# Two-layer attention and convolution trunk with dense and expert feed-forward blocks

A Trainium2 kernel in raw Bass, and a series of changes to it. Each change is traced through the code, then its result is given.

The kernel runs two layers, each an attention and depthwise-convolution front; a dense feed-forward follows the first and a routed expert feed-forward the second. `sp` streams weight slots into the six-deep `raw` ring, ACT writes their high part with `high`, DVE the remainder with `low`, and PE multiplies from the three-deep `w_part` rings. The semaphores `landed`, `w_high_done`, `w_low_done` and `w_used` count these steps slot by slot. The convolution is shared: DVE handles channel groups 0 and 1, ACT writes tap products for groups 2 and 3 into four `products` buffers, and Pool adds them into `cacc`. Order between engines, and between dependent steps on ACT, DVE or Pool, comes from semaphore waits.

## The inputs

The reference program's inputs, by name, type and shape:

~~~text
x: float32 [1, 256, 1024]
attn_norm_g: float32 [2, 1024]
w_in: float32 [2, 1024, 1792]
q_norm_g: float32 [2, 64]
k_norm_g: float32 [2, 64]
sinks: float32 [2, 8]
conv_w: float32 [2, 31, 512]
conv_b: float32 [2, 512]
conv_ln_g: float32 [2, 512]
conv_ln_b: float32 [2, 512]
w_out: float32 [2, 1024, 1024]
ffn_norm_g: float32 [2, 1024]
dense_w_gate: float32 [1, 1024, 2816]
dense_w_up: float32 [1, 1024, 2816]
dense_w_down: float32 [1, 2816, 1024]
w_router: float32 [1, 1024, 8]
moe_w_gate: float32 [1, 8, 1024, 3584]
moe_w_up: float32 [1, 8, 1024, 3584]
moe_w_down: float32 [1, 8, 3584, 1024]
~~~

## The kernel

This version passes the check below. Parts that the changes do not touch are left out, as marked.

~~~python
from contextlib import ExitStack
import concourse.bass as bass
from concourse import mybir
F32 = mybir.dt.float32
F32R = mybir.dt.float32r
I32 = mybir.dt.int32
ALU = mybir.AluOpType
ACT = mybir.ActivationFunctionType
AX = mybir.AxisListType
P = 128
WINDOW = 128
RAW_RING = 6
PART_RING = 3
SLOT = 2048
TERMS = ((0, 0), (0, 1), (1, 0))
def hybrid_trunk(nc, x, attn_norm_g, w_in, q_norm_g, k_norm_g, sinks, conv_w, conv_b, conv_ln_g,
                 conv_ln_b, w_out, ffn_norm_g, dense_w_gate, dense_w_up, dense_w_down,
                 w_router, moe_w_gate, moe_w_up, moe_w_down, out):
    _, S, D = x.shape
    L, _, IN_W = w_in.shape
    HD = q_norm_g.shape[1]
    NH = sinks.shape[1]
    TAPS, CW = conv_w.shape[1], conv_w.shape[2]
    AW = NH * HD
    KVW = (IN_W - AW - 2 * CW) // 2
    NKV = KVW // HD
    DFF = dense_w_gate.shape[2]
    NE, EFF = moe_w_gate.shape[1], moe_w_gate.shape[3]
    NB = S // P
    KC = D // P
    CC = CW // P
    HP = NH // 2
    PAD = TAPS - 1
    EPS = 1e-6
    NPRM = TAPS + 3
    assert NB == 2 and KC == 8 and CC == 4 and HD == 64 and NKV == 2 and NH == 8 and L == 2
    FRONT_SLOTS = 11
    DG = DFF // 256
    EG = EFF // 512
    S_FRONT = [0, FRONT_SLOTS + 3 * DG]
    S_DENSE = FRONT_SLOTS
    S_MOE = S_FRONT[1] + FRONT_SLOTS
    PAIR = 6 * 2 * EG
    S_OVER = S_MOE + NE * EG * 6
    OVER = 6 * EG
    def at(i, per, const):
        return const if i is None else i * per + const
    with ExitStack() as ctx:
        def sb(name, shape, dt=F32):
            return ctx.enter_context(nc.sbuf_tensor(name, shape, dt))
        def sem(name):
            return ctx.enter_context(nc.semaphore(name))
# ... lines 53 to 60 left out
        hpad = sb("hpad", [P, CC, PAD + S])
        cacc = sb("cacc", [P, CC, S])
        v_sb = sb("v_sb", [P, NB, KVW])
        sc0 = sb("sc0", [P, NH, P + 1])
        work_a = sb("work_a", [P, 3072])
        work_b = sb("work_b", [P, NH * (2 * P + 1)])
        warm = sb("warm", [P, 2])
        ndist = sb("ndist", [P, 2 * P])
        ident = sb("ident", [P, P])
        ones = sb("ones", [P, P])
        mean_w = sb("mean_w", [P, P])
        tri = sb("tri", [P, P])
        pcol = sb("pcol", [P, L, CC, NPRM])
# ... lines 74 to 109 left out
        ps = ctx.enter_context(nc.psum_tensor("ps", [P, 8, 512], F32))
        MAX_OVER = (2 * S) // (P + 1)
        y_dram = nc.dram_tensor("y_slots", ((NE + MAX_OVER) * P, D), F32, kind="Internal").ap()
        zero_r = sb("zero_r", [P, P], F32R)
        CONST_LOADS = 16 * 11
        DVE_CONSTS = 5
        GATHER_AT = 3
# ... lines 117 to 129 left out
        HEAD_COLS = L * CC * NPRM
# ... lines 131 to 228 left out
        VAL, GATE = AW + 2 * KVW, AW + 2 * KVW + CW
        def passes_in_all(eng):
            eng.wait_ge(over_ready, 1)
            return eng.value_load(before_i[0:1, NE:NE + 1], min_val=0, max_val=MAX_OVER)
        def overflow_passes(eng, n_passes, one_pass):
            with eng.If(n_passes > 0):
                with eng.Fori(0, NE) as e:
                    over = eng.value_load(over_i[0:1, bass.ds(e, 1)], min_val=0, max_val=1)
                    with eng.If(over > 0):
                        m = eng.value_load(before_i[0:1, bass.ds(e, 1)], min_val=0, max_val=MAX_OVER - 1)
                        one_pass(e, m)
                eng.sem_inc(passes_ended, 1)
# ... lines 241 to 248 left out
        def _(sp):
# ... lines 250 to 255 left out
            def front(l):
                b = S_FRONT[l]
                for n, col in enumerate((VAL, GATE, 0)):
                    for j in range(2):
                        load(b + 2 * n + j, w_in_v[l, :, 4 * j:4 * j + 4, col:col + 512], 4)
                    if l == 0 and n == 0:
                        constants()
                load(b + 6, w_in_v[l, :, :, AW:AW + 2 * KVW], 8)
                for j in range(4):
                    load(b + 7 + j, w_out_v[l, :, 2 * j:2 * j + 2, :], 2)
# ... lines 266 to 268 left out
            def dense_down(s, row, i=None):
                load(s, dd_v[:, bass.ds(row, 2), :], 2, i, 6)
# ... lines 271 to 277 left out
            def expert_steps(s, experts, following, i, per):
                groups = [(e, g) for e in experts for g in range(EG)]
                for n, (e, g) in enumerate(groups):
                    after = groups[n + 1] if n + 1 < len(groups) else following
                    if after is not None:
                        gate_up(s + 6 * n, *after, i, per)
                    down(s + 6 * n + (4 if after is not None else 0), e, g, i, per)
            def bcast(ap):
                return ap.partition_broadcast(P)
            def constants():
# ... lines 288 to 290 left out
                for r in range(2):
                    for n, g in enumerate((q_norm_g, k_norm_g)):
                        sp.dma_start(head_rows[n * L:(n + 1) * L, r * HD:(r + 1) * HD], g).then_inc(consts_loaded, 16)
                for l in range(L):
                    sp.dma_start(sink_b[:, l, :], bcast(sinks[l])).then_inc(consts_loaded, 16)
                sp.dma_start(wr[:, :, :], w_router.rearrange("o (k p) e -> p (o k) e", p=P)).then_inc(consts_loaded, 16)
            sp.dma_start(xr[:, 0, :], x_v[:, 0, :]).then_inc(x_loaded[0], 16)
            sp.dma_start(gnorm[:, 0, :], bcast(attn_norm_g[0])).then_inc(gain_loaded[0], 16)
            sp.dma_start(xr[:, 1, :], x_v[:, 1, :]).then_inc(x_loaded[1], 16)
            front(0)
            dense_gate_up(S_DENSE, 0)
# ... lines 302 to 305 left out
            dense_down(S_DENSE + 3 * DG - 1, 2 * (DG - 1))
            sp.wait_ge(h_done, 4)
            sp.dma_start(gnorm[:, 0, :], bcast(attn_norm_g[1])).then_inc(gain_loaded[0], 16)
            front(1)
            gate_up(S_MOE, 0, 0, None, 0)
            def one_pass(e, m):
                gate_up(S_OVER, e, 0, m, OVER)
                expert_steps(S_OVER + 4, (e,), None, m, OVER)
            with sp.Fori(0, NE // 2 - 1) as i:
                expert_steps(S_MOE + 4, (i * 2, i * 2 + 1), (i * 2 + 2, 0), i, PAIR)
            expert_steps(S_MOE + 4 + (NE // 2 - 1) * PAIR, (NE - 2, NE - 1), None, None, 0)
            overflow_passes(sp, passes_in_all(sp), one_pass)
            for t in range(NB):
                sp.wait_ge(combined, 2 * t + 2)
                sp.dma_start(out_v[:, t, :], xr[:, t, :]).then_inc(out_stored, 16)
            sp.wait_ge(out_stored, 16 * NB)
        @block.gpsimd
        def _(pool):
            pool.sem_inc(y_free, 1)
            pool.memset(ident[:, :], 0.0).then_inc(ident_ready, 1)
            pool.wait_ge(ident_ready, 1)
            pool.affine_select(out=ident[:, :], in_=ident[:, :], compare_op=ALU.not_equal, fill=1.0, base=0,
                               pattern=[[-1, P]], channel_multiplier=1).then_inc(ident_ready, 1)
            pool.memset(tri[:, :], 1.0).then_inc(pool_consts, 1)
            pool.memset(tri8[:, :, :], 1.0).then_inc(pool_consts, 1)
            pool.iota(iota_c[:, :].bitcast(I32), pattern=[[1, P]], base=0, channel_multiplier=0).then_inc(pool_consts, 1)
            pool.iota(base_ei[:, :], pattern=[[P, NE]], base=0, channel_multiplier=0).then_inc(pool_consts, 1)
# ... lines 333 to 347 left out
            def conv(l):
                for tap in range(1, TAPS):
                    n = TAPS * l + tap
                    pool.wait_ge(product_done, 2 * (n + 1))
                    if tap > 1:
                        pool.wait_ge(conv_pool, n - 1 - l)
                    pool.tensor_tensor(cacc[:, 2:4, :], cacc[:, 2:4, :], products[tap % 4], ALU.add).then_inc(conv_pool, 1)
                pool.wait_ge(conv_pool, (TAPS - 1) * (l + 1))
                pool.dma_start(gnorm[:, 1, :], ffn_norm_g[l].partition_broadcast(P)).then_inc(gain_loaded[1], 16)
            conv(0)
            pool.wait_ge(cat_low_done, 4)
            pool.memset(cacc[:, :, :], 0.0).then_inc(pool_consts, 1)
            pool.wait_ge(pool_consts, 13)
            for m in range(MAX_OVER):
                pool.dma_start(y_dram[(NE + m) * P:(NE + m + 1) * P, :], cacc[:, :, :].rearrange("p c t -> p (c t)")).then_inc(zeros_stored, 16)
            pool.wait_ge(zeros_stored, 16 * MAX_OVER)
            conv(1)
# ... lines 365 to 370 left out
            with pool.Fori(0, NE) as e:
                store(e)
            overflow_passes(pool, n_passes, lambda e, m: store(m + NE))
            pool.wait_ge(rows_ready, 1)
            pool.wait_ge(w_low_done, n_passes * OVER + S_OVER)
            pool.sem_inc(passes_ended, 1)
            for b in range(NB):
                for r in range(2):
                    pool.indirect_dma_start(out=y_rows[:, 2 * r + b, :], out_offset=None, in_=y_dram[:, :],
                                            in_offset=bass.IndirectOffsetOnAxis(ap=row_i[:, r, b:b + 1], axis=0)
                                            ).then_inc(rows_fetched[2 * r + b], 16)
        @block.scalar
        def _(act):
            def high(s, i=None, per=0):
                act.wait_ge(landed[s % RAW_RING], at(i, per // RAW_RING * 16, 16 * (s // RAW_RING + 1)))
                if s >= PART_RING:
                    act.wait_ge(w_used, at(i, per, s - PART_RING + 1))
                act.activation(w_part[0][:, s % PART_RING, :], raw[:, s % RAW_RING, :], ACT.Copy).then_inc(w_high_done, 1)
            def norm(q, slots, split=True):
                for b in range(NB):
                    if q == 0:
                        act.wait_ge(x_loaded[b], 16)
                    else:
                        act.wait_ge(x_added, 2 * (q - 1) + b + 1)
                    act.activation(h_td[:, b, :], xr[:, b, :], ACT.Square, accum_out=ss[:, q, b:b + 1]).then_inc(sq_done, 1)
                    act.wait_ge(sq_done, 2 * q + b + 1)
                    act.activation(rms[:, q, b:b + 1], ss[:, q, b:b + 1], ACT.Sqrt, scale=1.0 / D, bias=eps_t[:, :]).then_inc(rms_done, 1)
                for j in range(KC // 2):
                    if j % 2 == 0 and j // 2 < len(slots):
# ... lines 400 to 404 left out
                    else:
                        act.activation(hT_plain[:, 2 * j:2 * j + 2, :], src, ACT.Copy).then_inc(hT_plain_done, 1)
            def multiply(l, first, end):
                for tap in range(first, end):
                    if tap > 4:
                        act.wait_ge(conv_pool, (TAPS - 1) * l + tap - 4)
                    for c in range(2, CC):
                        w = pcol[:, l, c, tap:tap + 1]
                        src = hpad[:, c, tap:tap + S]
                        if tap == 0:
                            act.activation(cacc[:, c, :], src, ACT.Identity, scale=w, bias=pcol[:, l, c, TAPS:TAPS + 1]).then_inc(product_done, 1)
                        else:
                            act.activation(products[tap % 4][:, c - 2, :], src, ACT.Copy, scale=w).then_inc(product_done, 1)
            def load_table(function):
                act.activation(warm[:, 0:1], eps_t[:, :], function)
            def front(l):
                b = S_FRONT[l]
                if l == 0:
                    norm(0, (0, 1))
                    high(2)
                else:
# ... lines 426 to 446 left out
                act.wait_ge(qk_ss_done, 2 * l + 2)
                act.activation(qkr[:, :], qkss[:, :], ACT.Sqrt, scale=1.0 / HD, bias=eps_t[:, :]).then_inc(qk_rms_done, 1)
                multiply(l, 8, 10)
                multiply(l, 10, 11)
# ... lines 451 to 453 left out
                multiply(l, 11, 12)
                act.wait_ge(qk_turned, 2 * l + 2)
                act.activation(qT[:, :, :], ps[:, 4:6, :].rearrange("p a (j t) -> p (a j) t", j=2), ACT.Copy, scale=qkg[:, 0, l:l + 1]).then_inc(qkT_done, 1)
                multiply(l, 12, 16)
                high(b + 8)
                multiply(l, 16, 21)
                load_table(ACT.Exp)
                for t in range(NB):
                    if t:
                        multiply(l, 21, 26)
                    act.wait_ge(max_done, NB * l + t + 1)
                    for h in range(NH):
                        act.activation(scores[t][:, h, :], scores[t][:, h, :], ACT.Exp, bias=mx[:, t, h:h + 1],
                                       accum_out=psums[:, t, h:h + 1]).then_inc(exp_done, 1)
                for m in range(3):
                    act.wait_ge(p_turned, 3 * l + m + 1)
                    bank = (4, 0, 2)[m]
                    act.activation(pT[:, m, :, :], ps[:, bank:bank + 2, :].rearrange("p a (h q) -> p (a h) q", h=4), ACT.Copy).then_inc(pT_done, 1)
                    if m == 0:
                        multiply(l, 26, TAPS)
                for t in range(NB):
                    act.wait_ge(pv_done, NB * l + t + 1)
                    act.activation(cat[0][:, 0:HP, t * P:(t + 1) * P], ps[:, 6 + t, :].rearrange("p (j q) -> p j q", j=HP), ACT.Copy).then_inc(cat_high_done, 1)
                high(b + 9)
                load_table(ACT.Sqrt)
                act.wait_ge(ln_step, 2 * l + 1)
                act.activation(ln_sq, cacc[:, :, :], ACT.Square).then_inc(ln_sq_done, 1)
                act.wait_ge(ln_sum, 2 * l + 2)
                act.activation(ln_sd, ps[:, 1, 0:S], ACT.Sqrt, bias=eps_t[:, :]).then_inc(ln_sd_done, 1)
                high(b + 10)
                load_table(ACT.Silu)
                act.wait_ge(ln_step, 2 * l + 2)
                for c in range(CC):
                    act.activation(cacc[:, c, :], cacc[:, c, :], ACT.Silu, scale=pcol[:, l, c, TAPS + 1:TAPS + 2],
                                   bias=pcol[:, l, c, TAPS + 2:TAPS + 3]).then_inc(silu_c, 1)
                    if c % 2:
                        act.wait_ge(silu_c, CC * l + c + 1)
                        act.activation(cat[0][:, CC + c - 1:CC + c + 1, :], cacc[:, c - 1:c + 1, :], ACT.Copy).then_inc(cat_high_done, 1)
                load_table(ACT.Sqrt)
            def gather_high(i, per, e):
                for j in range(2):
                    act.wait_ge(gathered, at(i, 2 * per, 2 * e + j + 1))
                    act.activation(xg[0][:, 4 * j:4 * j + 4, e % 2, :], ps[:, (3, 6)[j], :].rearrange("p (k c) -> p k c", k=4), ACT.Copy).then_inc(xg_high_done, 1)
            def expert_steps(s, n, e, experts, following, i, pers):
                per_s, per_n, per_e = pers
                for k in range(experts * EG):
                    last = k == experts * EG - 1 and not following
                    t = s + 6 * k
                    if not last:
                        high(t + 2, i, per_s)
                    act.wait_ge(act_turned, at(i, per_n, n + k + 1))
                    act.activation(act_part[0][:, k % 2, :], ps[:, 2, :], ACT.Copy).then_inc(act_high_done, 1)
                    if not last:
                        high(t + 3, i, per_s)
                        act.wait_ge(w_used, at(i, per_s, t + 2))
                        act.activation(silu_t, ps[:, 0, :], ACT.Silu).then_inc(silu_done, 1)
                        high(t + 4, i, per_s)
                        high(t + 5, i, per_s)
                        if k % EG == GATHER_AT and (k // EG + 1 < experts or following):
                            gather_high(i, per_e, e + k // EG + 1)
                        high(t + 6, i, per_s)
                        high(t + 7, i, per_s)
                    if k % EG == EG - 1:
                        x_ = e + k // EG
                        act.wait_ge(w_used, at(i, per_s, t + (2 if last else 6)))
                        act.wait_ge(y_free, at(i, per_e, x_ + 1))
                        act.activation(y_sb, ps[:, 4:6, :].rearrange("p a n -> p (a n)"), ACT.Copy).then_inc(y_copied, 1)
# ... lines 521 to 559 left out
            def one_pass(e, m):
# ... lines 561 to 564 left out
                act.wait_ge(w_used, at(m, OVER, S_OVER + 2))
                act.activation(silu_t, ps[:, 0, :], ACT.Silu).then_inc(silu_done, 1)
                high(S_OVER + 4, m, OVER)
                high(S_OVER + 5, m, OVER)
# ... lines 569 to 571 left out
        def _(dve):
            steps = [0]
            def link(ins):
                steps[0] += 1
                ins.then_inc(dve_step, 1)
                dve.wait_ge(dve_step, steps[0])
            def low(s, i=None, per=0):
                dve.wait_ge(w_high_done, at(i, per, s + 1))
                r, q = s % RAW_RING, s % PART_RING
                dve.tensor_tensor(w_part[1][:, q, :], raw[:, r, :], w_part[0][:, q, :], ALU.subtract).then_inc(w_low_done, 1)
            def norm(q, slots, split=True):
                if q > 0:
                    for b in range(NB):
                        if b == 0:
                            dve.wait_ge(block0_projected, q)
                        else:
                            dve.wait_ge(w_used, (S_DENSE, S_FRONT[1], S_MOE)[q - 1])
                        dve.tensor_tensor(xr[:, b, :], xr[:, b, :], ps[:, 4 + 2 * b:6 + 2 * b, :].rearrange("p a n -> p (a n)"), ALU.add).then_inc(x_added, 1)
                for b in range(NB):
                    dve.wait_ge(rms_done, 2 * q + b + 1)
                    link(dve.reciprocal(rstd[:, q, b:b + 1], rms[:, q, b:b + 1]))
                    dve.wait_ge(gain_loaded[q % 2], 16 * (q // 2 + 1))
                    dve.scalar_tensor_tensor(out=h_td[:, b, :], in0=xr[:, b, :], scalar=rstd[:, q, b:b + 1],
                                             in1=gnorm[:, q % 2, :], op0=ALU.mult, op1=ALU.mult).then_inc(h_done, 1)
                if split:
                    for j in range(KC // 2):
                        if q == 0 and j % 2 == 0:
                            low(slots[j // 2])
                        dve.wait_ge(hT_high_done, 4 * q + j + 1)
                        dve.tensor_tensor(hT[1][:, 2 * j:2 * j + 2, :], ps[:, j, :].rearrange("p (k t) -> p k t", k=2),
                                          hT[0][:, 2 * j:2 * j + 2, :], ALU.subtract).then_inc(hT_low_done, 1)
                if q > 0:
                    for slot in slots:
                        low(slot)
            def conv(l, first, end):
                for tap in range(first, end):
                    for c in range(2):
                        n = 2 * (TAPS * l + tap) + c
                        w = pcol[:, l, c, tap:tap + 1]
                        src = hpad[:, c, tap:tap + S]
                        if tap == 0:
                            dve.tensor_scalar(cacc[:, c, :], src, w, pcol[:, l, c, TAPS:TAPS + 1],
                                              ALU.mult, ALU.add).then_inc(conv_dve, 1)
                        else:
                            dve.wait_ge(conv_dve, n - 1)
                            dve.scalar_tensor_tensor(out=cacc[:, c, :], in0=src, scalar=w, in1=cacc[:, c, :],
                                                     op0=ALU.mult, op1=ALU.add).then_inc(conv_dve, 1)
            def bias_and_max(l, t):
                n = P * (t + 1)
                dve.wait_ge(pool_consts, 12)
                dve.wait_ge(scored, NB * l + t + 1)
                banks = ps[:, 0:4, :] if t else ps[:, 6:8, :]
                raw_s = banks.rearrange("p a (h s) -> p (a h) s", s=n)
                for h in range(NH):
                    dve.scalar_tensor_tensor(out=scores[t][:, h, 0:n], in0=ndist[:, 2 * P - n:2 * P], scalar=2.0 ** (-8.0 * (h + 1) / NH),
                                             in1=raw_s[:, head_place(h), :], op0=ALU.mult, op1=ALU.add).then_inc(biased, 1)
                dve.tensor_copy(scores[t][:, :, n], sink_b[:, l, :]).then_inc(biased, 1)
                dve.wait_ge(biased, (NH + 1) * (NB * l + t + 1))
                link(dve.tensor_reduce(mx[:, t, :], scores[t], AX.X, ALU.max))
                dve.tensor_scalar(mx[:, t, :], mx[:, t, :], -1.0, None, ALU.mult).then_inc(max_done, 1)
            def normalise(l, t):
                n = P * (t + 1)
                dve.wait_ge(exp_done, NH * (NB * l + t + 1))
                link(dve.reciprocal(pinv[:, t, :], psums[:, t, :]))
                dve.tensor_tensor(scores[t][:, :, 0:n], scores[t][:, :, 0:n],
                                  pinv[:, t, :].unsqueeze(2).to_broadcast([P, NH, n]), ALU.mult).then_inc(probs_done, 1)
            def front(l):
# ... lines 639 to 650 left out
                if l == 0:
                    dve.wait_ge(prm_turned, 1)
                    dve.tensor_copy(pcol[:, :, :, :].rearrange("p l c n -> p (l c n)"), ps[:, 3, 0:HEAD_COLS]).then_inc(prm_ready, 1)
                    dve.tensor_scalar(qkg[:, 0, :], ps[:, 3, HEAD_COLS:HEAD_COLS + L], HD ** -0.5, None, ALU.mult).then_inc(prm_ready, 1)
                    dve.tensor_copy(qkg[:, 1, :], ps[:, 3, HEAD_COLS + L:HEAD_COLS + 2 * L]).then_inc(prm_ready, 1)
                    dve.wait_ge(prm_ready, 3)
# ... lines 657 to 659 left out
                dve.wait_ge(qk_sq_done, 2 * l + 1)
                dve.tensor_reduce(qkss[:, 0:NB * NH], q_sq.rearrange("p b (h d) -> p (b h) d", d=HD), AX.X, ALU.add).then_inc(qk_ss_done, 1)
                conv(l, 5, 7)
                dve.wait_ge(qk_sq_done, 2 * l + 2)
                dve.tensor_reduce(qkss[:, NB * NH:], k_sq.rearrange("p b (h d) -> p (b h) d", d=HD), AX.X, ALU.add).then_inc(qk_ss_done, 1)
                dve.wait_ge(qk_rms_done, l + 1)
                link(dve.reciprocal(qkr[:, :], qkr[:, :]))
                kr = qkr[:, NB * NH:].rearrange("p (b g) -> p b g", b=NB).unsqueeze(3).to_broadcast([P, NB, NKV, HD])
                k_ps = ps[:, 2, :].rearrange("p (b m d) -> p b m d", b=NB, d=HD)[:, :, 0:NKV, :]
                for r in range(2):
                    dve.tensor_tensor(kdup[:, :, :, r, :], k_ps, kr, ALU.mult).then_inc(qk_ready, 1)
                q3 = q_n.rearrange("p b (h d) -> p (b h) d", d=HD)
                dve.tensor_tensor(q3, ps[:, 0:2, :].rearrange("p b (h d) -> p (b h) d", d=HD),
                                  qkr[:, 0:NB * NH].unsqueeze(2).to_broadcast([P, NB * NH, HD]), ALU.mult).then_inc(qk_ready, 1)
                conv(l, 7, 13)
                low(b + 7)
                conv(l, 13, 16)
                bias_and_max(l, 0)
                conv(l, 16, 20)
                normalise(l, 0)
                bias_and_max(l, 1)
                conv(l, 20, 24)
                normalise(l, 1)
                conv(l, 24, TAPS)
                for t in range(NB):
                    dve.wait_ge(cat_high_done, 4 * l + t + 1)
                    dve.tensor_tensor(cat[1][:, 0:HP, t * P:(t + 1) * P], ps[:, 6 + t, :].rearrange("p (j q) -> p j q", j=HP),
                                      cat[0][:, 0:HP, t * P:(t + 1) * P], ALU.subtract).then_inc(cat_low_done, 1)
                low(b + 8)
                dve.wait_ge(ln_sum, 2 * l + 1)
                dve.tensor_tensor(cacc[:, :, :], cacc[:, :, :], ps[:, 0, 0:S].unsqueeze(1).to_broadcast([P, CC, S]), ALU.subtract).then_inc(ln_step, 1)
                low(b + 9)
                dve.wait_ge(ln_sd_done, l + 1)
                link(dve.reciprocal(ln_r, ln_sd))
                dve.tensor_tensor(cacc[:, :, :], cacc[:, :, :], ln_r.unsqueeze(1).to_broadcast([P, CC, S]), ALU.mult).then_inc(ln_step, 1)
                low(b + 10)
                for c in range(0, CC, 2):
                    dve.wait_ge(cat_high_done, 4 * l + 3 + c // 2)
                    dve.tensor_tensor(cat[1][:, CC + c:CC + c + 2, :], cacc[:, c:c + 2, :], cat[0][:, CC + c:CC + c + 2, :], ALU.subtract).then_inc(cat_low_done, 1)
            def route():
                dve.wait_ge(routed, 1)
                link(dve.tensor_copy(lg[:, :, :], ps[:, 4, 0:NB * NE].rearrange("p (b e) -> p b e", b=NB)))
                mine = lg[:, :, :].unsqueeze(3).to_broadcast([P, NB, NE, NE])
                other = lg[:, :, :].unsqueeze(2).to_broadcast([P, NB, NE, NE])
                dve.tensor_tensor(cmp_a[:, :, :, :], other, mine, ALU.is_gt)
                link(dve.tensor_tensor(cmp_b[:, :, :, :], other, mine, ALU.is_equal))
                link(dve.tensor_tensor(cmp_b[:, :, :, :], cmp_b[:, :, :, :], tri8[:, :, :].unsqueeze(1).to_broadcast([P, NB, NE, NE]), ALU.mult))
                link(dve.tensor_tensor(cmp_a[:, :, :, :], cmp_a[:, :, :, :], cmp_b[:, :, :, :], ALU.add))
                link(dve.tensor_reduce(rank[:, :, :], cmp_a[:, :, :, :], AX.X, ALU.add))
                link(dve.tensor_scalar(sel[:, :, :], rank[:, :, :], 2.0, None, ALU.is_lt))
                dve.sem_inc(sel_done, 1)
                for r in range(2):
                    link(dve.tensor_scalar(selr[:, r], rank[:, :, :], float(r), None, ALU.is_equal))
                for r in range(2):
                    link(dve.tensor_tensor(tmp8[:, r], selr[:, r], lg[:, :, :], ALU.mult))
                link(dve.tensor_reduce(top_l[:, :, :], tmp8[:, :, :, :], AX.X, ALU.add))
                dve.tensor_tensor(zt[:, :], top_l[:, 1], top_l[:, 0], ALU.subtract).then_inc(zdiff_done, 1)
                dve.wait_ge(counted, 1)
                link(dve.tensor_copy(pos[:, :, :], ps[:, 5, 0:NB * NE].rearrange("p (b e) -> p b e", b=NB)))
                link(dve.scalar_tensor_tensor(out=possel[:, :, :], in0=pos[:, :, :], scalar=1.0, in1=sel[:, :, :], op0=ALU.add, op1=ALU.mult))
                link(dve.tensor_scalar(possel[:, :, :], possel[:, :, :], -1.0, None, ALU.add))
                for e0, e1 in ((0, 1), (1, NE)):
                    for b in range(NB):
                        dve.tensor_tensor(onehot[:, b, e0:e1], iota_c[:, :].unsqueeze(1).to_broadcast([P, e1 - e0, P]),
                                          possel[:, b, e0:e1].unsqueeze(2).to_broadcast([P, e1 - e0, P]), ALU.is_equal).then_inc(onehot_done, 1)
            def place():
                link(dve.tensor_scalar(over_f[:, :], ps[:, 5, NB * NE:(NB + 1) * NE], float(P), None, ALU.is_gt))
# ... lines 727 to 751 left out
            def expert_steps(s, n, e, experts, following, i, pers):
                per_s, per_n, per_e = pers
                for k in range(experts * EG):
                    last = k == experts * EG - 1 and not following
                    t = s + 6 * k
                    if not last:
                        low(t + 2, i, per_s)
                    dve.wait_ge(act_high_done, at(i, per_n, DG + n + k + 1))
                    dve.tensor_tensor(act_part[1][:, k % 2, :], ps[:, 2, :], act_part[0][:, k % 2, :], ALU.subtract).then_inc(act_low_done, 1)
                    if last:
                        continue
                    low(t + 3, i, per_s)
                    low(t + 4, i, per_s)
                    low(t + 5, i, per_s)
                    if k % EG == GATHER_AT and (k // EG + 1 < experts or following):
                        gather_low(i, per_e, e + k // EG + 1)
                    dve.wait_ge(w_used, at(i, per_s, t + 4))
                    dve.wait_ge(silu_done, at(i, per_n, DG + n + k + 2))
                    dve.tensor_tensor(prod_t, ps[:, 1, :], silu_t, ALU.mult).then_inc(prod_done, 1)
                    low(t + 6, i, per_s)
                    low(t + 7, i, per_s)
# ... lines 773 to 785 left out
            dve.wait_ge(act_high_done, 1)
            dve.tensor_tensor(act_part[1][:, 0, :], prod_t, act_part[0][:, 0, :], ALU.subtract).then_inc(act_low_done, 1)
            low(b + 4)
            with dve.Fori(0, (DG - 1) // 2) as i:
                for u in range(2):
# ... lines 791 to 794 left out
                    dve.wait_ge(act_low_done, at(i, 2, u + 1))
                    dve.tensor_tensor(prod_t, ps[:, 2 * (1 - u) + 1, :], silu_t, ALU.mult).then_inc(prod_done, 1)
                    low(t + 4, i, 6)
                    dve.wait_ge(act_high_done, at(i, 2, u + 2))
                    dve.tensor_tensor(act_part[1][:, 1 - u, :], prod_t, act_part[0][:, 1 - u, :], ALU.subtract).then_inc(act_low_done, 1)
                    low(t + 5, i, 6)
            front(1)
            low(S_MOE)
            norm(3, (S_MOE + 1,), split=False)
            route()
            low(S_MOE + 2)
            gather_low(None, 0, 0)
            low(S_MOE + 3)
            place()
            n_passes = passes_in_all(dve)
            dve.wait_ge(w_used, S_MOE + 4)
            dve.wait_ge(silu_done, DG + 1)
            dve.tensor_tensor(prod_t, ps[:, 1, :], silu_t, ALU.mult).then_inc(prod_done, 1)
            low(S_MOE + 4)
            low(S_MOE + 5)
            with dve.Fori(0, NE // 2 - 1) as i:
                expert_steps(S_MOE + 4, 0, 0, 2, True, i, (PAIR, 2 * EG, 2))
            expert_steps(S_MOE + 4 + (NE // 2 - 1) * PAIR, (NE - 2) * EG, NE - 2, 2, False, None, (0, 0, 0))
            def one_pass(e, m):
                dve.tensor_scalar(pos[:, :, :], possel[:, :, :], -float(P), None, ALU.add).then_inc(shifted, 1)
                dve.wait_ge(shifted, m + 1)
                for b in range(NB):
                    dve.tensor_tensor(onehot[:, b], iota_c[:, :].unsqueeze(1).to_broadcast([P, NE, P]),
                                      pos[:, b, :].unsqueeze(2).to_broadcast([P, NE, P]), ALU.is_equal).then_inc(onehot_done, 1)
                for j in range(3):
                    low(S_OVER + j, m, OVER)
# ... lines 826 to 828 left out
                dve.wait_ge(w_used, at(m, OVER, S_OVER + 4))
                dve.wait_ge(silu_done, at(m, EG, DG + NE * EG + 1))
                dve.tensor_tensor(prod_t, ps[:, 1, :], silu_t, ALU.mult).then_inc(prod_done, 1)
                low(S_OVER + 5, m, OVER)
                expert_steps(S_OVER + 4, NE * EG, NE, 1, False, m, (OVER, EG, 1))
            overflow_passes(dve, n_passes, one_pass)
            for b in range(NB):
                for r in range(2):
                    dve.wait_ge(rows_fetched[2 * r + b], 16)
                    if r:
                        dve.wait_ge(combined, 2 * b + 1)
                    dve.scalar_tensor_tensor(out=xr[:, b, :], in0=y_rows[:, 2 * r + b, :], scalar=top_w[:, r, b:b + 1],
                                             in1=xr[:, b, :], op0=ALU.mult, op1=ALU.add).then_inc(combined, 1)
        @block.tensor
        def _(pe):
            def mm(out_, lhsT, rhs, start, stop=False):
                return pe.matmul(out_, lhsT, rhs, start=start, stop=stop, skip_group_check=True)
            def terms(out_, tokens, tidx, weights, widx, start, stop, weights_move=True):
# ... lines 847 to 851 left out
                return last
            def slot(s, k, i=None, per=0):
                pe.wait_ge(w_low_done, at(i, per, s + 1))
                return [part_slot(0, s, k), part_slot(1, s, k)]
            def order(last_slot):
                return [(0, 0), (0, 1), (1, 0), (1, 1)] if last_slot else [(0, 0), (1, 0), (0, 1), (1, 1)]
            def norm_turn(q):
                for b in range(NB):
                    pe.wait_ge(h_done, 2 * q + b + 1)
                    for k in range(KC):
                        last = pe.transpose(ps[:, k // 2, (k % 2) * S + b * P:(k % 2) * S + (b + 1) * P],
                                            h_td[:, b, k * P:(k + 1) * P], ident[:, :])
                        if b == 1 and k % 2:
                            last.then_inc(h_turned, 1)
            def front(l):
# ... lines 867 to 921 left out
                    last.then_inc(scored, 1)
                for m, (t, kb, bank) in enumerate(((0, 0, 4), (1, 0, 0), (1, 1, 2))):
                    pe.wait_ge(probs_done, NB * l + t + 1)
                    for h in range(NH):
                        last = pe.transpose(ps[:, bank + h // 4, (h % 4) * P:(h % 4 + 1) * P], scores[t][:, h, kb * P:(kb + 1) * P], ident[:, :])
                    last.then_inc(p_turned, 1)
                    if m == 1:
                        continue
                    pe.wait_ge(pT_done, 3 * l + (1, 3)[t])
                    for g in range(NKV):
                        for r in range(2):
                            h0 = g * (NH // NKV) + r
                            o = ps[r * HD:(r + 1) * HD, 6 + t, 2 * g * P:(2 * g + 2) * P]
                            for kb in range(t + 1):
                                last = mm(o, v_sb[:, kb, g * HD:(g + 1) * HD], pT[:, t + kb, h0:h0 + 3:2, :], kb == 0, kb == t)
                    last.then_inc(pv_done, 1)
                def project(j):
                    w = slot(b + 7 + j, 2)
                    for t, k in order(j == 3):
                        for hf in range(2):
                            last = terms(ps[:, 4 + 2 * t + hf, :], cat, (slice(None), 2 * j + k, slice(t * P, (t + 1) * P)), w, (slice(None), k, slice(hf * 512, (hf + 1) * 512)),
                                         j == 0 and k == 0, j == 3 and k == 1)
                        if j == 3 and (t, k) == (0, 1):
                            last.then_inc(block0_projected, 1)
                    last.then_inc(w_used, 1)
                pe.wait_ge(conv_dve, 2 * TAPS * (l + 1))
                pe.wait_ge(conv_pool, (TAPS - 1) * (l + 1))
                for c in range(CC):
                    last = mm(ps[:, 0, 0:S], mean_w[:, :], cacc[:, c, :], c == 0, c == CC - 1)
                last.then_inc(ln_sum, 1)
                pe.wait_ge(cat_low_done, 4 * l + 2)
                project(0)
                pe.wait_ge(ln_sq_done, l + 1)
                for c in range(CC):
                    last = mm(ps[:, 1, 0:S], mean_w[:, :], ln_sq[:, c, :], c == 0, c == CC - 1)
                last.then_inc(ln_sum, 1)
                project(1)
                pe.wait_ge(cat_low_done, 4 * l + 3)
                project(2)
                pe.wait_ge(cat_low_done, 4 * l + 4)
                project(3)
            def dense_gate_up(s, u, i=None):
                for m in range(2):
# ... lines 965 to 970 left out
            def dense_down(s, u, start, stop, i=None):
                w = slot(s, 2, i, 6)
                a = [t[:, u, :].rearrange("p (f t) -> p f t", f=2) for t in act_part]
                for t, f in order(stop):
                    for hf in range(2):
                        last = terms(ps[:, 4 + 2 * t + hf, :], a, (slice(None), f, slice(t * P, (t + 1) * P)), w, (slice(None), f, slice(hf * 512, (hf + 1) * 512)),
                                     start and f == 0, stop and f == 1)
                    if stop and (t, f) == (0, 1):
                        last.then_inc(block0_projected, 1)
                last.then_inc(w_used, 1)
# ... lines 981 to 999 left out
            def expert_steps(s, n, e, experts, following, i, pers, e_reg):
                per_s, per_n, per_e = pers
                for k in range(experts * EG):
                    last_step = k == experts * EG - 1 and not following
                    t = s + 6 * k
                    if not last_step:
                        pe.wait_ge(silu_done, at(i, per_n, DG + n + k + 1))
                        pe.wait_ge(prod_done, at(i, per_n, DG + n + k + 1))
                        nxt = (k + 1) // EG
                        if k % EG == EG - 1:
                            pe.wait_ge(xg_low_done, at(i, 2 * per_e, 2 * (e + nxt + 1)))
                        gate_up(t, (e + nxt) % 2, i, per_s)
                        if k % EG == GATHER_AT and (k // EG + 1 < experts or following):
                            gather(i, per_e, e + k // EG + 1, e_reg(k // EG + 1))
                    pe.wait_ge(act_low_done, at(i, per_n, DG + n + k + 1))
                    if k % EG == 0:
                        pe.wait_ge(y_copied, at(i, per_e, e + k // EG + 1))
                    for j in range(2):
                        w = slot(t + (0 if last_step else 4) + j, 2, i, per_s)
                        a = [p_[:, k % 2, :].rearrange("p (f c) -> p f c", f=4) for p_ in act_part]
                        for f in range(2):
                            for hf in range(2):
                                last = terms(ps[:, 4 + hf, :], a, (slice(None), 2 * j + f, slice(None)), w, (slice(None), f, slice(hf * 512, (hf + 1) * 512)),
                                             k % EG == 0 and j == 0 and f == 0, k % EG == EG - 1 and j == 1 and f == 1)
                        last.then_inc(w_used, 1)
                    if not last_step:
                        pe.wait_ge(prod_done, at(i, per_n, DG + n + k + 2))
                        turn_act()
# ... lines 1028 to 1040 left out
                    pe.wait_ge(act_low_done, at(i, 2, u + 1))
                    dense_down(t + 2, u, False, False, i)
            pe.wait_ge(act_low_done, DG)
            dense_down(S_FRONT[1] - 1, 0, False, True)
            front(1)
            norm_turn(3)
            pe.wait_ge(hT_plain_done, 4)
            for t in range(NB):
                for k in range(KC):
                    last = mm(ps[:, 4, t * NE:(t + 1) * NE], hT_plain[:, k, t * P:(t + 1) * P], wr[:, k, :], k == 0 and t == 0, k == KC - 1)
            last.then_inc(routed, 1)
            pe.wait_ge(sel_done, 1)
            pe.wait_ge(pool_consts, 12)
            mm(ps[:, 5, 0:NE], tri[:, :], sel[:, 0, :], True, True)
            mm(ps[:, 5, NE:2 * NE], tri[:, :], sel[:, 1, :], False)
            mm(ps[:, 5, NE:2 * NE], ones[:, :], sel[:, 0, :], False, True)
            mm(ps[:, 5, 2 * NE:3 * NE], ones[:, :], sel[:, 0, :], False)
            mm(ps[:, 5, 2 * NE:3 * NE], ones[:, :], sel[:, 1, :], False, True).then_inc(counted, 1)
            pe.wait_ge(onehot_done, 2)
            gather(None, 0, 0, 0)
# ... lines 1061 to 1080 left out
_INS = ["x", "attn_norm_g", "w_in", "q_norm_g", "k_norm_g", "sinks", "conv_w", "conv_b", "conv_ln_g", "conv_ln_b", "w_out",
        "ffn_norm_g", "dense_w_gate", "dense_w_up", "dense_w_down", "w_router", "moe_w_gate", "moe_w_up", "moe_w_down"]
def kernel(**inputs):
# ... lines 1084 to 1088 left out
    for name in _INS:
        a = np.ascontiguousarray(inputs[name])
        arrays[f"in_{name}"] = a
        args.append(nc.dram_tensor(f"in_{name}", a.shape, mybir.dt.from_np(a.dtype), kind="ExternalInput").ap())
    args.append(nc.dram_tensor("out", inputs["x"].shape, F32, kind="ExternalOutput").ap())
# ... lines 1094 to 1097 left out
~~~

## The check

Each version is built for the chip and then run in the instruction-level simulator with its race detector on. The run must end, and the outputs must be finite and agree with the reference within bounds. A version can fail by a data race (a PSUM bank conflict among them), a semaphore race, a deadlock, NaN or inf, wrong values, a read of memory that it has not written, or a refusal by the build. The simulator fills memory that was never written with NaN and refuses most reads of bytes that still belong to an earlier tile.

## Change 1, to the kernel above

~~~diff
--- before.py
+++ after.py
@@ -315,10 +315,9 @@
                 expert_steps(S_MOE + 4, (i * 2, i * 2 + 1), (i * 2 + 2, 0), i, PAIR)
             expert_steps(S_MOE + 4 + (NE // 2 - 1) * PAIR, (NE - 2, NE - 1), None, None, 0)
             overflow_passes(sp, passes_in_all(sp), one_pass)
-            for t in range(NB):
-                sp.wait_ge(combined, 2 * t + 2)
-                sp.dma_start(out_v[:, t, :], xr[:, t, :]).then_inc(out_stored, 16)
-            sp.wait_ge(out_stored, 16 * NB)
+            sp.wait_ge(combined, 4)
+            sp.dma_start(out_v, xr[:, :, :]).then_inc(out_stored, 16)
+            sp.wait_ge(out_stored, 16)
         @block.gpsimd
         def _(pool):
             pool.sem_inc(y_free, 1)
~~~

The change replaces the two per-block output transfers on `sp` with one transfer of all of `xr`, issued after `combined` reaches 4, and ends on `out_stored` at 16. Two things are to be checked: whether `combined` at 4 means that every write to both blocks of `xr` is complete, and whether `out_v` and `xr[:, :, :]` pair the same elements in one transfer that 16 fully counts.

On `dve` the last loop issues four `scalar_tensor_tensor` instructions, two values of `b` times two of `r`, and each carries `.then_inc(combined, 1)`. For `r` = 1 the line `dve.wait_ge(combined, 2 * b + 1)` asks for 1 or 3, so the second write to a block starts after the first is complete. A count of 4 needs all four completions. `sp.wait_ge(combined, 4)` stands ahead of the transfer, so both blocks of `xr` are final when it is issued.

The removed lines paired `out_v[:, t, :]` with `xr[:, t, :]` for `t` = 0 and 1, and the assert fixes `NB == 2`. `out_v` and `xr[:, :, :]` run over the same partition, block and column axes, so one transfer pairs the same elements and names each once.

That transfer adds 16 to `out_stored`. The Trainium skill's page "DMA: Bandwidth & Descriptors" states that only the full 16 means that all data has landed. `sp.wait_ge(out_stored, 16)` asks for exactly this, so `sp` ends after both blocks are stored.

Verdict: it passes the check.

Result: the version passed the check.

## Change 2, to the kernel above

~~~diff
--- before.py
+++ after.py
@@ -460,7 +460,7 @@
                 load_table(ACT.Exp)
                 for t in range(NB):
                     if t:
-                        multiply(l, 21, 26)
+                        multiply(l, 21, 28)
                     act.wait_ge(max_done, NB * l + t + 1)
                     for h in range(NH):
                         act.activation(scores[t][:, h, :], scores[t][:, h, :], ACT.Exp, bias=mx[:, t, h:h + 1],
@@ -470,17 +470,16 @@
                     bank = (4, 0, 2)[m]
                     act.activation(pT[:, m, :, :], ps[:, bank:bank + 2, :].rearrange("p a (h q) -> p (a h) q", h=4), ACT.Copy).then_inc(pT_done, 1)
                     if m == 0:
-                        multiply(l, 26, TAPS)
+                        multiply(l, 28, TAPS)
                 for t in range(NB):
                     act.wait_ge(pv_done, NB * l + t + 1)
                     act.activation(cat[0][:, 0:HP, t * P:(t + 1) * P], ps[:, 6 + t, :].rearrange("p (j q) -> p j q", j=HP), ACT.Copy).then_inc(cat_high_done, 1)
-                high(b + 9)
-                load_table(ACT.Sqrt)
                 act.wait_ge(ln_step, 2 * l + 1)
                 act.activation(ln_sq, cacc[:, :, :], ACT.Square).then_inc(ln_sq_done, 1)
+                load_table(ACT.Sqrt)
                 act.wait_ge(ln_sum, 2 * l + 2)
                 act.activation(ln_sd, ps[:, 1, 0:S], ACT.Sqrt, bias=eps_t[:, :]).then_inc(ln_sd_done, 1)
-                high(b + 10)
+                high(b + 9)
                 load_table(ACT.Silu)
                 act.wait_ge(ln_step, 2 * l + 2)
                 for c in range(CC):
@@ -490,6 +489,7 @@
                         act.wait_ge(silu_c, CC * l + c + 1)
                         act.activation(cat[0][:, CC + c - 1:CC + c + 1, :], cacc[:, c - 1:c + 1, :], ACT.Copy).then_inc(cat_high_done, 1)
                 load_table(ACT.Sqrt)
+                high(b + 10)
             def gather_high(i, per, e):
                 for j in range(2):
                     act.wait_ge(gathered, at(i, 2 * per, 2 * e + j + 1))
@@ -671,31 +671,31 @@
                 q3 = q_n.rearrange("p b (h d) -> p (b h) d", d=HD)
                 dve.tensor_tensor(q3, ps[:, 0:2, :].rearrange("p b (h d) -> p (b h) d", d=HD),
                                   qkr[:, 0:NB * NH].unsqueeze(2).to_broadcast([P, NB * NH, HD]), ALU.mult).then_inc(qk_ready, 1)
-                conv(l, 7, 13)
-                low(b + 7)
-                conv(l, 13, 16)
+                conv(l, 7, 16)
                 bias_and_max(l, 0)
-                conv(l, 16, 20)
+                conv(l, 16, 24)
                 normalise(l, 0)
                 bias_and_max(l, 1)
-                conv(l, 20, 24)
+                conv(l, 24, 29)
                 normalise(l, 1)
-                conv(l, 24, TAPS)
+                conv(l, 29, TAPS)
+                low(b + 7)
                 for t in range(NB):
+                    if t:
+                        dve.wait_ge(ln_sum, 2 * l + 1)
+                        dve.tensor_tensor(cacc[:, :, :], cacc[:, :, :], ps[:, 0, 0:S].unsqueeze(1).to_broadcast([P, CC, S]), ALU.subtract).then_inc(ln_step, 1)
                     dve.wait_ge(cat_high_done, 4 * l + t + 1)
                     dve.tensor_tensor(cat[1][:, 0:HP, t * P:(t + 1) * P], ps[:, 6 + t, :].rearrange("p (j q) -> p j q", j=HP),
                                       cat[0][:, 0:HP, t * P:(t + 1) * P], ALU.subtract).then_inc(cat_low_done, 1)
                 low(b + 8)
-                dve.wait_ge(ln_sum, 2 * l + 1)
-                dve.tensor_tensor(cacc[:, :, :], cacc[:, :, :], ps[:, 0, 0:S].unsqueeze(1).to_broadcast([P, CC, S]), ALU.subtract).then_inc(ln_step, 1)
-                low(b + 9)
                 dve.wait_ge(ln_sd_done, l + 1)
                 link(dve.reciprocal(ln_r, ln_sd))
                 dve.tensor_tensor(cacc[:, :, :], cacc[:, :, :], ln_r.unsqueeze(1).to_broadcast([P, CC, S]), ALU.mult).then_inc(ln_step, 1)
-                low(b + 10)
+                low(b + 9)
                 for c in range(0, CC, 2):
                     dve.wait_ge(cat_high_done, 4 * l + 3 + c // 2)
                     dve.tensor_tensor(cat[1][:, CC + c:CC + c + 2, :], cacc[:, c:c + 2, :], cat[0][:, CC + c:CC + c + 2, :], ALU.subtract).then_inc(cat_low_done, 1)
+                low(b + 10)
             def route():
                 dve.wait_ge(routed, 1)
                 link(dve.tensor_copy(lg[:, :, :], ps[:, 4, 0:NB * NE].rearrange("p (b e) -> p b e", b=NB)))
@@ -927,6 +927,13 @@
                     last.then_inc(p_turned, 1)
                     if m == 1:
                         continue
+                    if m == 2:
+                        pe.wait_ge(pT_done, 3 * l + 2)
+                        pe.wait_ge(conv_dve, 2 * TAPS * (l + 1))
+                        pe.wait_ge(conv_pool, (TAPS - 1) * (l + 1))
+                        for c in range(CC):
+                            last = mm(ps[:, 0, 0:S], mean_w[:, :], cacc[:, c, :], c == 0, c == CC - 1)
+                        last.then_inc(ln_sum, 1)
                     pe.wait_ge(pT_done, 3 * l + (1, 3)[t])
                     for g in range(NKV):
                         for r in range(2):
@@ -944,17 +951,12 @@
                         if j == 3 and (t, k) == (0, 1):
                             last.then_inc(block0_projected, 1)
                     last.then_inc(w_used, 1)
-                pe.wait_ge(conv_dve, 2 * TAPS * (l + 1))
-                pe.wait_ge(conv_pool, (TAPS - 1) * (l + 1))
-                for c in range(CC):
-                    last = mm(ps[:, 0, 0:S], mean_w[:, :], cacc[:, c, :], c == 0, c == CC - 1)
-                last.then_inc(ln_sum, 1)
-                pe.wait_ge(cat_low_done, 4 * l + 2)
-                project(0)
                 pe.wait_ge(ln_sq_done, l + 1)
                 for c in range(CC):
                     last = mm(ps[:, 1, 0:S], mean_w[:, :], ln_sq[:, c, :], c == 0, c == CC - 1)
                 last.then_inc(ln_sum, 1)
+                pe.wait_ge(cat_low_done, 4 * l + 2)
+                project(0)
                 project(1)
                 pe.wait_ge(cat_low_done, 4 * l + 3)
                 project(2)
@@ -1044,9 +1046,10 @@
             dense_down(S_FRONT[1] - 1, 0, False, True)
             front(1)
             norm_turn(3)
-            pe.wait_ge(hT_plain_done, 4)
-            for t in range(NB):
-                for k in range(KC):
+            for k in range(KC):
+                if k % 2 == 0:
+                    pe.wait_ge(hT_plain_done, k // 2 + 1)
+                for t in range(NB):
                     last = mm(ps[:, 4, t * NE:(t + 1) * NE], hT_plain[:, k, t * P:(t + 1) * P], wr[:, k, :], k == 0 and t == 0, k == KC - 1)
             last.then_inc(routed, 1)
             pe.wait_ge(sel_done, 1)
~~~

The change moves the mean matmul ahead of the second block's value matmuls, reorders `high`, `low`, `conv` and `multiply` around it, and makes `k` the router's outer loop. Two things are to be checked: whether the mean matmul enters `ps` bank 0 after its last reader, with `cacc` complete, and whether the `w_high_done`, `w_low_done` and `w_used` waits around `project` form no cycle.

PE's transposes for `m` = 1 fill banks 0 and 1. The added wait on `pT_done` at `3 * l + 2` covers ACT's copy out of them, their last read. `conv_dve` at `2 * TAPS * (l + 1)` and `conv_pool` at `(TAPS - 1) * (l + 1)` cover every tap, so `cacc` is complete. `high(b + 9)` needs `w_used` at b + 7, below any `project`; `high(b + 10)` needs b + 8 from `project(0)`, which needs `cat_low_done` and `low(b + 7)`. No cycle forms.

`load_table` writes `warm[:, 0:1]` and raises no semaphore. `load_table(ACT.Sqrt)` now follows the `ln_sq` Square. ACT's wait on `ln_sum` at `2 * l + 2` reaches back through `ln_sq_done` to that Square only, one instruction too early.

The waits inside `high(b + 9)` concern that slot's landing and the use of slot b + 6. `load_table(ACT.Silu)` then writes the same column; the wait on `ln_step`, which follows from `ln_sd_done`, comes after it. The two writes are unordered, a data race. No printed line reads `warm`, so the outputs need not suffer.

Verdict: it fails with a data race.

Result: the version failed with a data race.

~~~text
RaceCondition: Single-core race (core 0)
WRITE(warm) without proper synchronization with prior op WRITE(warm) which is Activation instruction #111, but this WRITE is only synchronized with Activation instructions through #110.
Prior Instruction I-1868 : ACT Activation out=[dt.float32@warm_set:[[2, 128], [1, 1]]] in=[dt.float32@eps_t_set:[[1, 128], [1, 1]], 0, 1, 0] func=ActivationFunctionType.Sqrt 
Current Instruction I-1874 : ACT Activation out=[dt.float32@warm_set:[[2, 128], [1, 1]]] in=[dt.float32@eps_t_set:[[1, 128], [1, 1]], 0, 1, 0] func=ActivationFunctionType.Silu 
~~~

## Change 3, on top of change 1

~~~diff
--- before.py
+++ after.py
@@ -373,8 +373,8 @@
             pool.wait_ge(rows_ready, 1)
             pool.wait_ge(w_low_done, n_passes * OVER + S_OVER)
             pool.sem_inc(passes_ended, 1)
-            for b in range(NB):
-                for r in range(2):
+            for r in range(2):
+                for b in range(NB):
                     pool.indirect_dma_start(out=y_rows[:, 2 * r + b, :], out_offset=None, in_=y_dram[:, :],
                                             in_offset=bass.IndirectOffsetOnAxis(ap=row_i[:, r, b:b + 1], axis=0)
                                             ).then_inc(rows_fetched[2 * r + b], 16)
@@ -464,16 +464,15 @@
                     for h in range(NH):
                         act.activation(scores[t][:, h, :], scores[t][:, h, :], ACT.Exp, bias=mx[:, t, h:h + 1],
                                        accum_out=psums[:, t, h:h + 1]).then_inc(exp_done, 1)
+                multiply(l, 26, TAPS)
+                high(b + 9)
                 for m in range(3):
                     act.wait_ge(p_turned, 3 * l + m + 1)
                     bank = (4, 0, 2)[m]
                     act.activation(pT[:, m, :, :], ps[:, bank:bank + 2, :].rearrange("p a (h q) -> p (a h) q", h=4), ACT.Copy).then_inc(pT_done, 1)
-                    if m == 0:
-                        multiply(l, 26, TAPS)
                 for t in range(NB):
                     act.wait_ge(pv_done, NB * l + t + 1)
                     act.activation(cat[0][:, 0:HP, t * P:(t + 1) * P], ps[:, 6 + t, :].rearrange("p (j q) -> p j q", j=HP), ACT.Copy).then_inc(cat_high_done, 1)
-                high(b + 9)
                 load_table(ACT.Sqrt)
                 act.wait_ge(ln_step, 2 * l + 1)
                 act.activation(ln_sq, cacc[:, :, :], ACT.Square).then_inc(ln_sq_done, 1)
@@ -831,11 +830,11 @@
                 low(S_OVER + 5, m, OVER)
                 expert_steps(S_OVER + 4, NE * EG, NE, 1, False, m, (OVER, EG, 1))
             overflow_passes(dve, n_passes, one_pass)
-            for b in range(NB):
-                for r in range(2):
+            for r in range(2):
+                for b in range(NB):
                     dve.wait_ge(rows_fetched[2 * r + b], 16)
                     if r:
-                        dve.wait_ge(combined, 2 * b + 1)
+                        dve.wait_ge(combined, b + 1)
                     dve.scalar_tensor_tensor(out=xr[:, b, :], in0=y_rows[:, 2 * r + b, :], scalar=top_w[:, r, b:b + 1],
                                              in1=xr[:, b, :], op0=ALU.mult, op1=ALU.add).then_inc(combined, 1)
         @block.tensor
@@ -924,8 +923,7 @@
                     for h in range(NH):
                         last = pe.transpose(ps[:, bank + h // 4, (h % 4) * P:(h % 4 + 1) * P], scores[t][:, h, kb * P:(kb + 1) * P], ident[:, :])
                     last.then_inc(p_turned, 1)
-                    if m == 1:
-                        continue
+                for t in range(NB):
                     pe.wait_ge(pT_done, 3 * l + (1, 3)[t])
                     for g in range(NKV):
                         for r in range(2):
~~~

The change makes `r` the outer loop of the row fetches and combines, finishes `multiply` and `high(b + 9)` before the `pT` copies, and issues all probability transposes before the value matmuls. Two things are to be checked: whether `combined` at `b + 1` covers the earlier write to the same `xr` block, and whether the `p_turned`, `pT_done` and `w_used` waits can all be met in the new order.

Each fetch has its own semaphore, `rows_fetched[2 * r + b]`, awaited at 16, so Pool's issue order is free. The combines on `dve` now run (`r`, `b`) = (0, 0), (0, 1), (1, 0), (1, 1) and raise `combined` to 1, 2, 3, 4. For `r` = 1, `dve.wait_ge(combined, b + 1)` asks for 1 on block 0 and 2 on block 1, exactly the earlier write to that block. `sp` waits for 4, which is all of them.

PE's three transpose groups use banks 4-5, 0-1 and 2-3, wait only on `probs_done`, and bring `p_turned` to `3 * l + 3` before any `pT_done` wait. Both blocks' exps stand on ACT ahead of `multiply(l, 26, TAPS)`, which waits only for `conv_pool`; Pool raises that from `product_done`.

`high(b + 9)` needs `w_used` at b + 7. Slot b + 6 holds the key columns that scoring uses, and `project` opens only later slots, so that count precedes `scored`. ACT then copies all three groups, and PE's waits at `3 * l + 1` and `3 * l + 3` are met.

Verdict: it passes the check.

Result: the version passed the check.

## Change 4, to the kernel above

~~~diff
--- before.py
+++ after.py
@@ -457,14 +457,16 @@
                 multiply(l, 12, 16)
                 high(b + 8)
                 multiply(l, 16, 21)
-                load_table(ACT.Exp)
+                high(b + 9)
+                multiply(l, 21, 23)
                 for t in range(NB):
                     if t:
-                        multiply(l, 21, 26)
+                        multiply(l, 23, 27)
                     act.wait_ge(max_done, NB * l + t + 1)
                     for h in range(NH):
                         act.activation(scores[t][:, h, :], scores[t][:, h, :], ACT.Exp, bias=mx[:, t, h:h + 1],
                                        accum_out=psums[:, t, h:h + 1]).then_inc(exp_done, 1)
+                multiply(l, 27, TAPS)
                 for m in range(3):
                     act.wait_ge(p_turned, 3 * l + m + 1)
                     bank = (4, 0, 2)[m]
~~~

In the scalar `front`, the change replaces `load_table(ACT.Exp)` with `high(b + 9)` and `multiply(l, 21, 23)`, makes the range between the blocks 23 to 27, and adds `multiply(l, 27, TAPS)` before the `pT` loop. Two things are to be checked: whether each tap raises `product_done` exactly as often as `conv` counts, and whether each slot raises `w_high_done` exactly once.

`multiply` raises `product_done` twice per tap, for `c` = 2 and 3, and Pool's `conv` waits for `2 * (n + 1)`. The ranges are now 21 to 23, 23 to 27 and 27 to `TAPS`, yet `multiply(l, 26, TAPS)` under `if m == 0:` is still there. Taps 26 to `TAPS - 1` run twice.

The second tap 26 writes `products[26 % 4]`, buffer 2, after waiting for `conv_pool` at `(TAPS - 1) * l + 22`, when tap 22 has been added. The last tap T with remainder 2 is at least `TAPS - 4`, and the first pass wrote its product into the same buffer. ACT's `conv_pool` waits so far ask for at most `(TAPS - 1) * l + TAPS - 5`, at least one short of `(TAPS - 1) * l + T`. Its `p_turned` wait at `3 * l + 1` leads back only to block 0's exps, which precede these products. The new write is unordered against the earlier ACT write: a data race, and Pool could add the wrong tap.

`high(b + 9)` also runs twice, so `w_high_done` is one ahead for `low(b + 10)`. Its repeat stands after the `pT` loop, so the products collide first.

Verdict: it fails with a data race.

Result: the version failed with a data race.

~~~text
RaceCondition: Single-core race (core 0)
WRITE(gnorm) without proper synchronization with prior op WRITE(gnorm) which is Activation instruction #103, but this WRITE is only synchronized with Activation instructions through #88.
Prior Instruction I-1856 : ACT Activation wait:S[conv_pool]>=26 out=[dt.float32@gnorm_set+1024:[[2048, 128], [1, 256]]] in=[dt.float32@hpad_set+602:[[1144, 128], [1, 256]], 0, dt.float32@pcol_set+98:[[272, 128], [1, 1]], 0] func=ActivationFunctionType.Copy  update:S[product_done]++1
Current Instruction I-1861 : ACT Activation wait:S[conv_pool]>=22 out=[dt.float32@gnorm_set+1024:[[2048, 128], [1, 256]]] in=[dt.float32@hpad_set+598:[[1144, 128], [1, 256]], 0, dt.float32@pcol_set+94:[[272, 128], [1, 1]], 0] func=ActivationFunctionType.Copy  update:S[product_done]++1
~~~

## Change 5, on top of change 3

~~~diff
--- before.py
+++ after.py
@@ -674,8 +674,8 @@
                 conv(l, 13, 16)
                 bias_and_max(l, 0)
                 conv(l, 16, 20)
+                bias_and_max(l, 1)
                 normalise(l, 0)
-                bias_and_max(l, 1)
                 conv(l, 20, 24)
                 normalise(l, 1)
                 conv(l, 24, TAPS)
@@ -697,17 +697,17 @@
             def route():
                 dve.wait_ge(routed, 1)
                 link(dve.tensor_copy(lg[:, :, :], ps[:, 4, 0:NB * NE].rearrange("p (b e) -> p b e", b=NB)))
-                mine = lg[:, :, :].unsqueeze(3).to_broadcast([P, NB, NE, NE])
-                other = lg[:, :, :].unsqueeze(2).to_broadcast([P, NB, NE, NE])
-                dve.tensor_tensor(cmp_a[:, :, :, :], other, mine, ALU.is_gt)
-                link(dve.tensor_tensor(cmp_b[:, :, :, :], other, mine, ALU.is_equal))
-                link(dve.tensor_tensor(cmp_b[:, :, :, :], cmp_b[:, :, :, :], tri8[:, :, :].unsqueeze(1).to_broadcast([P, NB, NE, NE]), ALU.mult))
-                link(dve.tensor_tensor(cmp_a[:, :, :, :], cmp_a[:, :, :, :], cmp_b[:, :, :, :], ALU.add))
+                for b in range(NB):
+                    mine = lg[:, b, :].unsqueeze(2).to_broadcast([P, NE, NE])
+                    other = lg[:, b, :].unsqueeze(1).to_broadcast([P, NE, NE])
+                    link(dve.tensor_tensor(cmp_a[:, b], other, mine, ALU.is_gt))
+                    link(dve.tensor_tensor(cmp_b[:, b], other, mine, ALU.is_equal))
+                    link(dve.tensor_tensor(cmp_b[:, b], cmp_b[:, b], tri8[:, :, :], ALU.mult))
+                    link(dve.tensor_tensor(cmp_a[:, b], cmp_a[:, b], cmp_b[:, b], ALU.add))
                 link(dve.tensor_reduce(rank[:, :, :], cmp_a[:, :, :, :], AX.X, ALU.add))
-                link(dve.tensor_scalar(sel[:, :, :], rank[:, :, :], 2.0, None, ALU.is_lt))
-                dve.sem_inc(sel_done, 1)
                 for r in range(2):
                     link(dve.tensor_scalar(selr[:, r], rank[:, :, :], float(r), None, ALU.is_equal))
+                dve.tensor_tensor(sel[:, :, :], selr[:, 0], selr[:, 1], ALU.add).then_inc(sel_done, 1)
                 for r in range(2):
                     link(dve.tensor_tensor(tmp8[:, r], selr[:, r], lg[:, :, :], ALU.mult))
                 link(dve.tensor_reduce(top_l[:, :, :], tmp8[:, :, :, :], AX.X, ALU.add))
@@ -805,10 +805,10 @@
             low(S_MOE + 3)
             place()
             n_passes = passes_in_all(dve)
+            low(S_MOE + 4)
             dve.wait_ge(w_used, S_MOE + 4)
             dve.wait_ge(silu_done, DG + 1)
             dve.tensor_tensor(prod_t, ps[:, 1, :], silu_t, ALU.mult).then_inc(prod_done, 1)
-            low(S_MOE + 4)
             low(S_MOE + 5)
             with dve.Fori(0, NE // 2 - 1) as i:
                 expert_steps(S_MOE + 4, 0, 0, 2, True, i, (PAIR, 2 * EG, 2))
~~~

The change runs `bias_and_max(l, 1)` before `normalise(l, 0)`, compares router logits per block, forms `sel` from the two `selr` masks, and moves `low(S_MOE + 4)` ahead of the `prod_t` product. Two things are to be checked: whether `scored` for the second block can arrive before `probs_done` for the first, and whether `sel` holds the same mask, complete before each reader uses it.

On PE, `last.then_inc(scored, 1)` stands in the loop ahead of the `m` loop, and the `probs_done` waits are inside the `m` loop. `scored` therefore reaches `NB * l + 2` without any probabilities. `bias_and_max(l, 0)` still runs first, so `biased`, 9 per block, and `max_done` count in block order. ACT's exps need only `max_done`; they raise `exp_done` by 8, and `normalise(l, 0)` asks for `NH * (NB * l + 1)`.

Each block's comparisons use the same operands as before, one `b` at a time, and every step is linked. `rank` is a sum of comparisons, a whole number from 0 up, so `rank` below 2 means 0 or 1. `selr[:, 0]` and `selr[:, 1]` are never both 1, and their sum is the same mask. Both `selr` writes are linked before the addition, which raises `sel_done` on completion. PE waits for it, and `possel` reads `sel` after `counted`, which PE raises after its own reads.

`low(S_MOE + 4)` follows `passes_in_all(dve)`, so `over_ready` is set. `high(S_MOE + 4)` needs `w_used` at `S_MOE + 2`, which takes `low` up to slot `S_MOE + 1` and not the moved-past product.

Verdict: it passes the check.

Result: the version passed the check.

## Change 6, to the kernel above

~~~diff
--- before.py
+++ after.py
@@ -460,7 +460,7 @@
                 load_table(ACT.Exp)
                 for t in range(NB):
                     if t:
-                        multiply(l, 21, 26)
+                        multiply(l, 21, 28)
                     act.wait_ge(max_done, NB * l + t + 1)
                     for h in range(NH):
                         act.activation(scores[t][:, h, :], scores[t][:, h, :], ACT.Exp, bias=mx[:, t, h:h + 1],
@@ -470,7 +470,7 @@
                     bank = (4, 0, 2)[m]
                     act.activation(pT[:, m, :, :], ps[:, bank:bank + 2, :].rearrange("p a (h q) -> p (a h) q", h=4), ACT.Copy).then_inc(pT_done, 1)
                     if m == 0:
-                        multiply(l, 26, TAPS)
+                        multiply(l, 28, TAPS)
                 for t in range(NB):
                     act.wait_ge(pv_done, NB * l + t + 1)
                     act.activation(cat[0][:, 0:HP, t * P:(t + 1) * P], ps[:, 6 + t, :].rearrange("p (j q) -> p j q", j=HP), ACT.Copy).then_inc(cat_high_done, 1)
@@ -671,9 +671,7 @@
                 q3 = q_n.rearrange("p b (h d) -> p (b h) d", d=HD)
                 dve.tensor_tensor(q3, ps[:, 0:2, :].rearrange("p b (h d) -> p (b h) d", d=HD),
                                   qkr[:, 0:NB * NH].unsqueeze(2).to_broadcast([P, NB * NH, HD]), ALU.mult).then_inc(qk_ready, 1)
-                conv(l, 7, 13)
-                low(b + 7)
-                conv(l, 13, 16)
+                conv(l, 7, 16)
                 bias_and_max(l, 0)
                 conv(l, 16, 20)
                 normalise(l, 0)
@@ -682,12 +680,14 @@
                 normalise(l, 1)
                 conv(l, 24, TAPS)
                 for t in range(NB):
+                    if t:
+                        low(b + 7)
                     dve.wait_ge(cat_high_done, 4 * l + t + 1)
                     dve.tensor_tensor(cat[1][:, 0:HP, t * P:(t + 1) * P], ps[:, 6 + t, :].rearrange("p (j q) -> p j q", j=HP),
                                       cat[0][:, 0:HP, t * P:(t + 1) * P], ALU.subtract).then_inc(cat_low_done, 1)
-                low(b + 8)
                 dve.wait_ge(ln_sum, 2 * l + 1)
                 dve.tensor_tensor(cacc[:, :, :], cacc[:, :, :], ps[:, 0, 0:S].unsqueeze(1).to_broadcast([P, CC, S]), ALU.subtract).then_inc(ln_step, 1)
+                low(b + 8)
                 low(b + 9)
                 dve.wait_ge(ln_sd_done, l + 1)
                 link(dve.reciprocal(ln_r, ln_sd))
@@ -1044,9 +1044,10 @@
             dense_down(S_FRONT[1] - 1, 0, False, True)
             front(1)
             norm_turn(3)
-            pe.wait_ge(hT_plain_done, 4)
-            for t in range(NB):
-                for k in range(KC):
+            for k in range(KC):
+                if k % 2 == 0:
+                    pe.wait_ge(hT_plain_done, k // 2 + 1)
+                for t in range(NB):
                     last = mm(ps[:, 4, t * NE:(t + 1) * NE], hT_plain[:, k, t * P:(t + 1) * P], wr[:, k, :], k == 0 and t == 0, k == KC - 1)
             last.then_inc(routed, 1)
             pe.wait_ge(sel_done, 1)
~~~

The change shifts two taps of `multiply` earlier, moves `low(b + 7)` between the two `cat` subtractions and `low(b + 8)` after the mean subtraction, and makes `k` the router's outer loop. Two things are to be checked: whether the later `low` calls still let `project` and `high` proceed without a cycle, and whether both blocks' router sums accumulate correctly when interleaved in `ps` bank 4.

On ACT `high(b + 8)` stands ahead of the exps, and `normalise(l, 1)` has waited for those exps. So `w_high_done` is already at b + 9 when `low(b + 7)` and `low(b + 8)` ask for b + 8 and b + 9. `project(0)` needs `cat_low_done` at `4 * l + 2` and `low(b + 7)`; both come before `dve` waits for `ln_sum` at `2 * l + 1`, which PE raises ahead of `project(0)`. `high(b + 9)` needs `w_used` at b + 7, below any `project`; `high(b + 10)` needs `project(0)`. `low(b + 8)` and `low(b + 9)` precede the `ln_sd_done` wait, so no wait points back.

The router's start flag, `k == 0 and t == 0`, is still set only on the first matmul into bank 4. The Trainium skill's page "PSUM — Partial Sum Buffer" states that such a matmul clears the written bits of the whole bank, and that later ones overwrite where a bit is clear and add where it is set. Block 1's columns are thus overwritten at `k` = 0 and added to afterwards. Waits of 1 to 4 on `hT_plain_done` match ACT's copies of two `k` each.

Verdict: it passes the check.

Result: the version passed the check.
